# A change to a kernel

A Trainium2 kernel in Tile for eight cores. Each change is traced through the code before it is run; then its result is given, and at the end why.

## The inputs

From the reference program:

~~~python
D_MODEL = 1024
BATCH = 1
SEQ = 512
DEPTH = 1
CONV_WIDTH = D_MODEL
CONV_K = 3
RET_HEADS = 4
RET_QK_DIM = D_MODEL // RET_HEADS
RET_V_DIM = 2 * RET_QK_DIM
RET_QK = RET_HEADS * RET_QK_DIM
RET_V = RET_HEADS * RET_V_DIM
CHUNK = 128
ROPE_BASE = 10000.0
D_FF = -(-8 * D_MODEL // (3 * 256)) * 256
EPS = 1e-6
IN_SIZES = (CONV_WIDTH, CONV_WIDTH, CONV_WIDTH, RET_QK, RET_QK, RET_V, RET_V, D_MODEL, D_MODEL)
N_IN = sum(IN_SIZES)
kernel_name = "hybrid_shortconv_retention_gated_block"
_drawn_inputs = setup_float32
def setup_float32(seed: int = 0) -> dict:
    key = jax.random.key(0)
    ks = jax.random.split(key, 16)
    f32 = jnp.float32
    def normal(k, shape, scale):
        return jax.random.normal(k, shape, f32) * scale
    def gain(k, shape):
        return 1.0 + 0.05 * jax.random.normal(k, shape, f32)
    base_logit = jnp.log(2.0 ** (5.0 + jnp.arange(RET_HEADS, dtype=f32)) - 1.0)
    return {
        "x": jax.random.normal(ks[0], (BATCH, SEQ, D_MODEL), f32),
        "g_mix": gain(ks[1], (DEPTH, D_MODEL)),
        "w_in": normal(ks[2], (DEPTH, D_MODEL, N_IN), D_MODEL ** -0.5),
        "w_conv": normal(ks[3], (DEPTH, CONV_K, CONV_WIDTH), CONV_K ** -0.5),
        "dec_f": base_logit[None] + 0.01 * jax.random.normal(ks[4], (DEPTH, RET_HEADS), f32),
        "dec_b": base_logit[None] + 0.01 * jax.random.normal(ks[5], (DEPTH, RET_HEADS), f32),
        "g_ret": gain(ks[6], (DEPTH, RET_V)),
        "w_a_out": normal(ks[7], (DEPTH, CONV_WIDTH, D_MODEL), CONV_WIDTH ** -0.5),
        "w_r_out": normal(ks[8], (DEPTH, RET_V, D_MODEL), RET_V ** -0.5),
        "w_o": normal(ks[9], (DEPTH, D_MODEL, D_MODEL), D_MODEL ** -0.5),
        "g_ffn": gain(ks[10], (DEPTH, D_MODEL)),
        "w_ff_gate": normal(ks[11], (DEPTH, D_MODEL, D_FF), D_MODEL ** -0.5),
        "w_ff_up": normal(ks[12], (DEPTH, D_MODEL, D_FF), D_MODEL ** -0.5),
        "w_ff_down": normal(ks[13], (DEPTH, D_FF, D_MODEL), D_FF ** -0.5),
        "g_final": gain(ks[14], (D_MODEL,)),
    }
def setup_float32(seed=0):
    import zlib
    import numpy as np
    out = dict(_drawn_inputs(seed))
    spreads = {}
    factors = {'g_ret': 3.725}
    for name, (base, spread) in spreads.items():
        noise = np.random.default_rng([zlib.crc32(name.encode()), seed]).standard_normal(out[name].shape)
        drawn = base * np.exp(spread * noise) if base else spread * noise
        out[name] = __import__('jax').numpy.asarray(drawn.astype(out[name].dtype))
    for name, factor in factors.items():
        out[name] = (out[name] * factor).astype(out[name].dtype)
    return out
def setup_inputs():
    return {k: jnp.asarray(v).astype(jnp.bfloat16) for k, v in setup_float32(0).items()}
~~~

## The kernel

This version passes the check below.

~~~python
import numpy as np
import concourse.bass as bass
import concourse.tile as tile
from concourse import mybir
from concourse.libnrt import PhysicalAddress
from concourse.replica_groups import get_dma_mask_from_physical, logical_to_physical_core_id
BF = mybir.dt.bfloat16
F32 = mybir.dt.float32
ACT = mybir.ActivationFunctionType
OP = mybir.AluOpType
EPS = 1e-6
NWARM = 5
NSEM = 39
GROUPS = [list(range(8))]
XC, GB, GC, Q0, K0, V0, GS, GA, GR = 0, 1024, 2048, 3072, 4096, 5120, 7168, 9216, 10240
def input_shard_spec():
    return {}
def _rope_tables():
    d = 256
    freqs = 10000.0 ** (-np.arange(0, d, 2, dtype=np.float32) / d)
    ang = np.arange(512, dtype=np.float32)[:, None] * freqs[None, :]
    cs = np.stack([np.cos(ang).T, np.sin(ang).T], axis=1)
    return np.stack([cs / 16, cs])
def kernel(tc, ins, outs):
    nc = tc.nc
    out = outs[0]
    w_in = ins["w_in"]
    import ml_dtypes
    rope_d = nc.inline_tensor(_rope_tables().astype(ml_dtypes.bfloat16), name="rope_tab")
    pid = nc.sync.partition_id()
    vpid = nc.vector.partition_id()
    head = pid // 2
    par = pid % 2
    with (
        tc.sbuf_pool(name="cp", bufs=1) as cp,
        tc.sbuf_pool(name="wk", bufs=2) as wk,
        tc.psum_pool(name="pmm", bufs=6) as pmm,
        tc.psum_pool(name="psm", bufs=2) as psm,
        tc.manual_schedule(),
    ):
        def sb(shape, dt, name):
            return cp.tile(shape, dt, name=name)
        def rsqrt(o, mean_square):
            nc.gpsimd.tensor_scalar(o, mean_square, EPS, None, op0=OP.add)
            nc.gpsimd.tensor_tensor(o, o, mhalf[:, 0 : o.shape[-1]], op=OP.pow)
        qk = sb([128, 2, 2, 2, 256], BF, "qk")
        v_own, v_par = sb([128, 4, 256], BF, "v_own"), sb([128, 4, 256], BF, "v_par")
        gs_par = sb([128, 2, 256], BF, "gs_par")
        a_all = [sb([128, 8, 128], BF, f"a_all{h}") for h in range(2)]
        r_all = [sb([128, 4, 256], BF, "r_all00"), sb([128, 4, 256], BF, "r_all01"), sb([128, 4, 512], BF, "r_all1")]
        m_all = [[sb([128, 4, 128], BF, f"m_all{h}{m}") for m in range(2)] for h in range(2)]
        x2_all = sb([128, 2, 4, 4, 128], BF, "x2_all")
        x2o = sb([128, 2, 2, 128], BF, "x2o")
        ss_all = [sb([128, 8, 1], F32, f"ss_all{h}") for h in range(2)]
        f_all = [[sb([128, 8, 256], BF, f"f_all{h}{f}") for f in range(2)] for h in range(2)]
        fs_all = sb([128, 8, 3, 128], BF, "fs_all")
        o_all = [sb([128, 8, 128], BF, f"o_all{i}") for i in range(4)]
        os_all = [sb([128, 8, 1], F32, f"os_all{i}") for i in range(4)]
        shared = [t[:] for t in [qk, v_par, gs_par, *a_all, *r_all, *m_all[0], *m_all[1], x2_all, x2o, *ss_all, *f_all[0], *f_all[1], fs_all, *o_all, *os_all]]
        ld = nc.sync.dma_start
        ld2 = nc.scalar.dma_start
        dec = sb([128, 2, 4], BF, "dec")
        rows = sb([8, 128], BF, "rows")
        rows2 = sb([9, 128], BF, "rows2")
        ld2(out=rows[:], in_=ins["g_mix"][0, :].rearrange("(k p) -> k p", p=128))
        x_sb = sb([128, 4, 1024], BF, "x_sb")
        xv = ins["x"][0, :, :].rearrange("(t p) c -> p t c", p=128)
        def wtile(name, n, k=8):
            return sb([128, k, n], BF, name)
        def wload(t, src):
            ld(out=t, in_=src.rearrange("(k p) c -> p k c", p=128))
        wqk, wv, wgs = wtile("wqk", 256), wtile("wv", 256), wtile("wgs", 256)
        wxc, wgc, wgb = (wtile(n, 128) for n in ("wxc", "wgc", "wgb"))
        wga, wgr, wa, wr, wo = wtile("wga", 256), wtile("wgr", 256), wtile("wa", 256), wtile("wr", 256, 16), wtile("wo", 256)
        xo = sb([128, 2, 256], BF, "xo")
        wg, wu = (wtile(n, 256) for n in ("wg", "wu"))
        wgs2, wus2 = (wtile(n, 384) for n in ("wgs2", "wus2"))
        wd = wtile("wd", 128, 22)
        rope = sb([128, 2, 512], BF, "rope")
        gfin = sb([128, 128], BF, "gfin")
        for c in range(4):
            ld(out=x_sb[:, :, c * 256 : c * 256 + 256], in_=xv[:, :, c * 256 : c * 256 + 256])
            if c >= 2:
                i = c - 2
                wload(
                    wqk[:, 4 * i : 4 * i + 4, :],
                    w_in[0, i * 512 : i * 512 + 512, bass.ds(Q0 + head * 256 + par * 1024, 256)],
                )
        ld(out=rope[:], in_=rope_d[bass.ds(par, 1), :, :, :].rearrange("o p a s -> (o p) a s"))
        wload(wv[:], w_in[0, :, bass.ds(V0 + pid * 256, 256)])
        wload(wxc[:], w_in[0, :, bass.ds(XC + pid * 128, 128)])
        wload(wgs[:], w_in[0, :, bass.ds(GS + pid * 256, 256)])
        wload(wgc[:], w_in[0, :, bass.ds(GC + pid * 128, 128)])
        ld(out=rows2[0:2, :], in_=ins["g_ffn"][0, bass.ds(head * 256, 256)].rearrange("(k p) -> k p", p=128))
        ld(out=rows2[2:5, :], in_=ins["w_conv"][0, :, bass.ds(pid * 128, 128)])
        ld(out=rows2[5:9, :], in_=ins["g_ret"][0, bass.ds(head * 512, 512)].rearrange("(k p) -> k p", p=128))
        def cols256(w):
            return w[0, :, bass.ds(head * 256, 256)]
        quad, quarter = pid // 4, pid % 4
        def ff_cols(n, at, width=256):
            return ins[n][0, :, bass.ds(at, width)]
        ff_own = quad * 1408 + quarter * 256
        ff_shared = quad * 1408 + 1024
        wz = sb([128, 512], BF, "wz")
        nc.vector.memset(wz[:], 0.0)
        def keep_warm(n):
            ps = psm.tile([128, 512], F32, name="sm")
            for _ in range(n):
                nc.tensor.matmul(ps[:], lhsT=wz[:, 0:128], rhs=wz[:], start=True, stop=True)
        keep_warm(NWARM)
        ones_b = sb([128, 128], BF, "ones_b")
        nc.vector.memset(ones_b[:], 1.0)
        onesf = sb([128, 128], F32, "onesf")
        nc.vector.memset(onesf[:], 1.0)
        mhalf = sb([128, 4], F32, "mhalf")
        nc.vector.memset(mhalf[:], -0.5)
        epsc = sb([128, 1], F32, "epsc")
        nc.vector.memset(epsc[:], EPS)
        dif = sb([128, 896], F32, "dif")
        nc.gpsimd.iota(
            dif[:], pattern=[[1, 896]], base=-384, channel_multiplier=-1, allow_small_or_imprecise_dtypes=True
        )
        nc.gpsimd.dma_start(out=dec[:, 0, :], in_=ins["dec_f"][0, :].partition_broadcast(128))
        nc.gpsimd.dma_start(out=dec[:, 1, :], in_=ins["dec_b"][0, :].partition_broadcast(128))
        dmid = dif[:, 384:512]
        identf = sb([128, 128], F32, "identf")
        nc.vector.tensor_scalar(identf[:], dmid, 0.0, None, op0=OP.is_equal)
        identt = sb([128, 128], BF, "identt")
        nc.vector.tensor_copy(identt[:], identf[:])
        ident = identt[:]
        ident2 = sb([128, 128], BF, "ident2")
        nc.vector.tensor_scalar(ident2[:], identf[:], 2.0, None, op0=OP.mult)
        lgt = sb([128, 2, 4], F32, "lgt")
        dummy = sb([128, 1], F32, "dummy")
        nc.scalar.activation(dummy[:], epsc[:], ACT.Softplus)
        dtab = sb([128, 896], BF, "dtab")
        lgh = sb([128, 3], F32, "lgh")
        dp = sb([128, 128], F32, "dp")
        dn_ = sb([128, 128], F32, "dn_")
        lgf, nb = lgh[:, 2:3], lgh[:, 1:2]
        with tc.collective(replica_groups=GROUPS, shared_outs=shared, sems=NSEM) as cc:
            sems = list(cc.sems)
            done = sems.pop(0)
            done_inc, sources = [0], []
            def bcast(dst, src, repeat=None, rearrange=None):
                s = sems.pop(0)
                inc = cc.remote_dma_broadcast_einops(
                    dst, src, remote_sem=s, repeat=repeat, rearrange=rearrange, local_sem=done
                )
                done_inc[0] += nc.gpsimd.remote_dma_broadcast_local_sem_inc
                sources.append(src)
                cc.wait_inc(s, inc, acquire=[dst])
            def to_partner(pick, acquire):
                s = sems.pop(0)
                n = 0
                for arm in tc.SwitchCoreId([mybir.EngineType.Pool], n=128):
                    me = int(arm.logical) % 8
                    phys = logical_to_physical_core_id(int(arm.logical) - me + (me ^ 1))
                    pa = PhysicalAddress.from_phys(phys)
                    mask = get_dma_mask_from_physical(arm.pa.phys, phys)
                    n = bin(mask).count("1")
                    dst, src = pick(me)
                    cc.remote_dma(
                        dst, src, remote_sem=s, pid=pa.pnc, routing_id=arm.pa.rid, dma_engine_mask=mask, local_sem=done
                    )
                    sources.append(src)
                done_inc[0] += n
                cc.wait_inc(s, n, acquire=acquire)
            def to_half(pick, acquire):
                s = sems.pop(0)
                for arm in tc.SwitchCoreId([mybir.EngineType.Pool], n=128):
                    me = int(arm.logical) % 8
                    peers = []
                    for d in (2, 4, 6):
                        phys = logical_to_physical_core_id(int(arm.logical) - me + (me ^ d))
                        peers.append((get_dma_mask_from_physical(arm.pa.phys, phys), PhysicalAddress.from_phys(phys)))
                    free, sends = 0xFFFF, []
                    dst, src = pick(me)
                    for mask, pa in sorted(peers, key=lambda m: bin(m[0]).count("1")):
                        own = [e for e in range(16) if (mask & free) >> e & 1]
                        own = sorted(own, key=lambda e: e // 4 % 2)[:4]
                        assert len(own) == 4
                        mask = sum(1 << e for e in own)
                        free &= ~mask
                        sends.append(
                            bass.RemoteDMATransfer(
                                src=bass.Src(src),
                                dst=bass.Dst(dst, rid=arm.pa.rid, pnc=pa.pnc, write_sem=s.sem),
                                dma_engine_mask=mask,
                            )
                        )
                    cc.remote_dma_fused(sends, local_sem=done)
                    sources.append(src)
                done_inc[0] += 12
                cc.wait_inc(s, 12, acquire=acquire)
            cols = sb([128, 17], F32, "cols")
            ptc = psm.tile([128, 8], BF, name="sm")
            nc.tensor.transpose(ptc[:], rows[:], ident[0:8, 0:8])
            nc.vector.tensor_copy(cols[:, 0:8], ptc[:])
            hT = sb([128, 8, 512], BF, "hT")
            def transpose_x(k):
                pt = pmm.tile([128, 512], BF, name="mm")
                for t in range(4):
                    nc.tensor.transpose(
                        pt[:, t * 128 : t * 128 + 128], x_sb[:, t, k * 128 : k * 128 + 128], ident
                    )
                if k % 2 == 0:
                    nc.vector.tensor_scalar(hT[:, k, :], pt[:], cols[:, k : k + 1], None, op0=OP.mult)
                else:
                    nc.scalar.activation(hT[:, k, :], pt[:], ACT.Copy, scale=cols[:, k : k + 1])
            def proj_qk(j, i):
                for k in range(4 * i, 4 * i + 4):
                    nc.tensor.matmul(
                        ps_qk[j][:],
                        lhsT=wqk[:, k, j * 128 : j * 128 + 128],
                        rhs=hT[:, k, :],
                        start=(k == 0),
                        stop=(k == 7),
                    )
            for k in range(6):
                transpose_x(k)
            nc.scalar.activation(lgt[:], dec[:], ACT.Softplus, scale=-1.0)
            ps_qk = [pmm.tile([128, 512], F32, name="mm") for _ in range(2)]
            proj_qk(0, 0)
            for k in (6, 7):
                transpose_x(k)
            proj_qk(1, 0)
            proj_qk(0, 1)
            proj_qk(1, 1)
            def proj_T(w, between=None):
                ps = pmm.tile([128, 512], F32, name="mm")
                for k in range(8):
                    if between is not None and k == between[0]:
                        between[1]()
                    nc.tensor.matmul(ps[:], lhsT=w[:, k, :], rhs=hT[:, k, :], start=(k == 0), stop=(k == 7))
                return ps
            def proj_tok(w, t, o):
                for k in range(8):
                    nc.tensor.matmul(
                        o,
                        lhsT=hT[:, k, t * 128 : t * 128 + 128],
                        rhs=w[:, k, :],
                        start=(k == 0),
                        stop=(k == 7),
                    )
            nrm = sb([128, 2, 512], BF, "nrm")
            rn = sb([128, 2, 512], BF, "rn")
            junk = [t[:].rearrange("p i s -> p (i s)") for t in (nrm, rn)]
            msx = sb([128, 4], F32, "msx")
            rsx = sb([128, 4], F32, "rsx")
            rsx2 = sb([128, 4], F32, "rsx2")
            em = sb([128, 4], F32, "em")
            def sum_sq(t):
                if t % 2 == 0:
                    nc.scalar.activation(
                        junk[0], x_sb[:, t, :], ACT.Square, scale=1.0 / 32, accum_out=msx[:, t : t + 1]
                    )
                else:
                    nc.vector.scalar_tensor_tensor(
                        junk[1],
                        x_sb[:, t, :],
                        1.0 / 1024,
                        x_sb[:, t, :],
                        op0=OP.mult,
                        op1=OP.mult,
                        accum_out=msx[:, t : t + 1],
                    )
            nc.vector.tensor_copy(lgh[:, 0:2], lgt[:, :, bass.ds(vpid // 2, 1)].rearrange("p a o -> p (a o)"))
            nc.vector.tensor_scalar(lgh[:, 2:3], lgh[:, 0:1], -1.0, None, op0=OP.mult)
            nc.gpsimd.tensor_scalar(dp[:], dmid, 0.0, lgf, op0=OP.max, op1=OP.mult)
            nc.gpsimd.tensor_scalar(dn_[:], dmid, 0.0, nb, op0=OP.min, op1=OP.mult)
            nc.gpsimd.tensor_tensor(dp[:], dp[:], dn_[:], op=OP.add)
            for t in (0, 1, 3):
                sum_sq(t)
            raw = sb([128, 2, 512], BF, "raw")
            for j in range(2):
                nc.scalar.copy(raw[:, j, :], ps_qk[j][:])
            sum_sq(2)
            nc.scalar.activation(dummy[:], epsc[:], ACT.Exp)
            rsqrt(rsx[:], msx[:])
            pr = [[sb([128, 512], BF, f"pr{i}{j}") for j in range(2)] for i in range(2)]
            for i, j in ((0, 0), (1, 0), (1, 1), (0, 1)):
                nc.vector.tensor_tensor(pr[i][j][:], raw[:, j, :], rope[:, i, :], op=OP.mult)
            vpar = vpid % 2
            own = qk[:, bass.ds(vpar, 1), :, :, :].rearrange("p o h j s -> p (o h) j s")
            def halves(t):
                return t[:].rearrange("p (h s) -> p h s", h=2)
            nc.vector.tensor_tensor(own[:, :, 0, :], halves(pr[0][0]), halves(pr[1][1]), op=OP.subtract)
            nc.vector.tensor_tensor(own[:, :, 1, :], halves(pr[1][0]), halves(pr[0][1]), op=OP.add)
            nc.vector.tensor_copy(wgb[:, 0, 0:1], own[:, 0, 1, 0:1])
            to_partner(
                lambda me: (qk[:, 1, :, :, :], qk[:, 1, :, :, :])
                if me % 2
                else (qk[:, 0, 0, :, :], qk[:, 0, 1, :, :]),
                [qk[:]],
            )
            diag = sb([128, 4, 128], BF, "diag")
            for t in range(4):
                nc.vector.tensor_scalar(diag[:, t, :], ident, rsx[:, t : t + 1], None, op0=OP.mult)
            wload(wgb[:], w_in[0, :, bass.ds(GB + pid * 128, 128)])
            wload(wga[:], w_in[0, :, bass.ds(GA + head * 256, 256)])
            wload(wgr[:], w_in[0, :, bass.ds(GR + head * 256, 256)])
            wload(wa[:], cols256(ins["w_a_out"]))
            nc.vector.tensor_tensor(rsx2[:], rsx[:], rsx[:], op=OP.mult)
            nc.vector.tensor_scalar(em[:], msx[:], EPS, EPS, op0=OP.add, op1=OP.mult)
            for c in range(2):
                ps = pmm.tile([128, 2, 256], F32, name="mm")
                for i in range(2):
                    proj_tok(wv, 2 * c + i, ps[:, i, :])
                for i in range(2):
                    t = 2 * c + i
                    nc.scalar.activation(v_own[:, t, :], ps[:, i, :], ACT.Copy, scale=rsx2[:, t : t + 1])
                if c == 0:
                    nc.scalar.activation(dtab[:, 512:896], dif[:, 512:896], ACT.Exp, scale=lgf)
                    nc.scalar.activation(dtab[:, 0:384], dif[:, 0:384], ACT.Exp, scale=nb)
                    nc.scalar.activation(dtab[:, 384:512], dp[:], ACT.Exp)
            to_partner(lambda me: (v_par[:], v_own[:]), [v_par[:]])
            prb = psm.tile([128, 512], F32, name="sm")
            nc.tensor.matmul(prb[:], lhsT=ones_b[:], rhs=diag[:].rearrange("p t c -> p (t c)"), start=True, stop=True)
            rb = sb([128, 512], BF, "rb")
            rb2 = sb([128, 512], F32, "rb2")
            nc.scalar.activation(rb2[:], prb[:], ACT.Square)
            nc.scalar.copy(rb[:], prb[:])
            ptc = psm.tile([128, 10], BF, name="sm")
            nc.tensor.transpose(ptc[:, 0:9], rows2[:], ident[0:9, 0:9])
            nc.vector.tensor_copy(cols[:, 8:17], ptc[:, 0:9])
            hTo = wqk
            nc.vector.tensor_copy(hTo[:], hT[:, :, bass.ds(vpar * 256, 256)])
            rbo = sb([128, 256], BF, "rbo")
            nc.vector.tensor_copy(rbo[:], rb[:, bass.ds(vpar * 256, 256)])
            nc.vector.tensor_copy(xo[:], x_sb[:, bass.ds(vpar * 2, 2), bass.ds((vpid // 2) * 256, 256)])
            ps_x = proj_T(wxc)
            xcr = sb([128, 512], F32, "xcr")
            nc.vector.tensor_tensor(xcr[:], ps_x[:], rb2[:], op=OP.mult)
            nc.vector.tensor_copy(wr[:, 0, 0:1], xcr[:, 0:1])
            for i in range(2):
                wload(wr[:, 8 * i : 8 * i + 8, :], cols256(ins["w_r_out"])[i * 1024 : i * 1024 + 1024, :])
            sT = sb([128, 4, 256], BF, "sT")
            for g in range(2):
                ps = pmm.tile([128, 2, 256], F32, name="mm")
                for i in range(2):
                    for j in range(2):
                        nc.tensor.matmul(
                            ps[:, i, :],
                            lhsT=qk[:, 1, g, j, i * 128 : i * 128 + 128],
                            rhs=qk[:, 0, 0, j, :],
                            start=(j == 0),
                            stop=(j == 1),
                        )
                for i in range(2):
                    b = 2 * g + i
                    nc.vector.tensor_tensor(
                        sT[:, b, :], ps[:, i, :], dtab[:, bass.ds(vpar * 256 + (384 - 128 * b), 256)], op=OP.mult
                    )
            nc.vector.tensor_copy(wo[:, 0, 0:1], sT[:, 3, 0:1])
            wload(wo[:], cols256(ins["w_o"]))
            def pairs(t):
                return t[:].rearrange("p (c i s) -> p i c s", c=2, i=2)
            ps_c = proj_T(wgc)
            u = sb([128, 514], F32, "u")
            nc.vector.memset(u[:, 0:1], 0.0)
            nc.vector.memset(u[:, 513:514], 0.0)
            nc.vector.tensor_tensor(u[:, 1:513], ps_c[:], xcr[:], op=OP.mult)
            cv = sb([128, 512], F32, "cv")
            nc.scalar.activation(cv[:], u[:, 0:512], ACT.Copy, scale=cols[:, 10:11])
            nc.vector.scalar_tensor_tensor(cv[:], u[:, 1:513], cols[:, 11:12], cv[:], op0=OP.mult, op1=OP.add)
            nc.vector.scalar_tensor_tensor(cv[:], u[:, 2:514], cols[:, 12:13], cv[:], op0=OP.mult, op1=OP.add)
            nc.vector.tensor_tensor(cv[:], cv[:], rb[:], op=OP.mult)
            gs = sb([128, 4, 256], BF, "gs")
            for c in range(2):
                ps = pmm.tile([128, 2, 256], F32, name="mm")
                for i in range(2):
                    proj_tok(wgs, 2 * c + i, ps[:, i, :])
                for i in range(2):
                    t = 2 * c + i
                    nc.scalar.activation(gs[:, t, :], ps[:, i, :], ACT.Silu, scale=rsx[:, t : t + 1])
            def partner_half(me):
                o = 2 * (1 - me % 2)
                return gs_par[:], gs[:, o : o + 2, :]
            to_partner(partner_half, [gs_par[:]])
            nc.vector.tensor_copy(wg[:, 0, 0:1], gs[:, 3, 0:1])
            wload(wg[:], ff_cols("w_ff_gate", ff_own))
            wload(wu[:], ff_cols("w_ff_up", ff_own))
            def wd_load(lo, hi):
                ld(
                    out=wd[:, lo:hi, :],
                    in_=ins["w_ff_down"][0, lo * 128 : hi * 128, bass.ds(pid * 128, 128)].rearrange(
                        "(n p) c -> p n c", p=128
                    ),
                )
            wd_load(0, 5)
            st = sb([128, 2, 6], F32, "st")
            mv = sb([128, 2, 2], F32, "mv")
            rs = sb([128, 2], F32, "rs")
            nmr = sb([128, 2], F32, "nmr")
            rT = sb([128, 2, 4, 128], BF, "rT")
            gs_own = gs[:, bass.ds(vpar * 2, 2), :]
            em_own = em[:, bass.ds(vpar * 2, 2)]
            rets = []
            def retention(i):
                ret = pmm.tile([128, 512], F32, name="mm")
                for o, v in ((0, v_own), (256, v_par)):
                    for b in range(4):
                        nc.tensor.matmul(
                            ret[:, o : o + 256],
                            lhsT=sT[:, b, i * 128 : i * 128 + 128],
                            rhs=v[:, b, :],
                            start=(b == 0),
                            stop=(b == 3),
                        )
                nc.vector.bn_stats(st[:, i, :], ret[:])
                nc.vector.bn_aggr(mv[:, i, :], st[:, i, :])
                nc.vector.tensor_tensor(rs[:, i : i + 1], mv[:, i, 1:2], em_own[:, i : i + 1], op=OP.add)
                nc.gpsimd.tensor_tensor(rs[:, i : i + 1], rs[:, i : i + 1], mhalf[:, 0:1], op=OP.pow)
                rets.append(ret)
            def ret_norm(i):
                nc.vector.scalar_tensor_tensor(
                    nmr[:, i : i + 1], mv[:, i, 0:1], -1.0, rs[:, i : i + 1], op0=OP.mult, op1=OP.mult
                )
                nc.scalar.activation(
                    nrm[:, i, :], rets[i][:], ACT.Identity, bias=nmr[:, i : i + 1], scale=rs[:, i : i + 1]
                )
            retention(0)
            ret_norm(0)
            retention(1)
            def ret_gate(i):
                for o, g in ((0, gs_own), (256, gs_par)):
                    at = vpar * 256 if o == 0 else (1 - vpar) * 256
                    nc.vector.tensor_tensor(
                        rn[:, i, bass.ds(at, 256)], nrm[:, i, o : o + 256], g[:, i, :], op=OP.mult
                    )
            def ret_send(i):
                for g in range(2):
                    pt = psm.tile([128, 2, 128], BF, name="sm")
                    for e in range(2):
                        b = 2 * g + e
                        nc.tensor.transpose(pt[:, e, :], rn[:, i, b * 128 : b * 128 + 128], ident)
                    for e in range(2):
                        b = 2 * g + e
                        if g == 0:
                            nc.scalar.activation(rT[:, i, b, :], pt[:, e, :], ACT.Copy, scale=cols[:, 13 + b : 14 + b])
                        else:
                            nc.vector.tensor_scalar(
                                rT[:, i, b, :], pt[:, e, :], cols[:, 13 + b : 14 + b], None, op0=OP.mult
                            )
                parts = ((r_all[0], 0, 2), (r_all[1], 2, 4)) if i == 0 else ((r_all[2], 0, 4),)
                def src(lo, hi):
                    return rT[:, i, lo:hi, :].rearrange("p e s -> p (e s)")
                for r, lo, hi in parts:
                    nc.vector.tensor_copy(r[:, bass.ds(vpid // 2, 1), :].rearrange("p o s -> p (o s)"), src(lo, hi))
                for r, lo, hi in parts:
                    to_half(lambda me: (r[:, me // 2, :], src(lo, hi)), [r[:]])
            ret_gate(0)
            ret_norm(1)
            ps_b = proj_T(wgb)
            aT = sb([128, 2, 2, 128], BF, "aT")
            def conv_send(h):
                dup = wgs[:, 4 * h : 4 * h + 4, :]
                nc.vector.tensor_tensor(aT[:, h, :, :], pairs(ps_b)[:, h], pairs(cv)[:, h], op=OP.mult)
                nc.vector.tensor_copy(
                    dup, aT[:, h, :, :].rearrange("p c s -> p (c s)").unsqueeze(1).to_broadcast([128, 4, 256])
                )
                bcast(
                    a_all[h][:],
                    dup.rearrange("p d (c s) -> p (d c) s", c=2),
                    rearrange="R p S f -> S p R f"
                )
            ta = sb([128, 2, 2, 128], BF, "ta")
            tr = sb([128, 2, 2, 128], BF, "tr")
            def gate_mm(w, i):
                ps = pmm.tile([128, 2, 128], F32, name="mm")
                cs = slice(i * 128, i * 128 + 128)
                for m in range(2):
                    for k in range(8):
                        nc.tensor.matmul(
                            ps[:, m, :],
                            lhsT=w[:, k, m * 128 : m * 128 + 128],
                            rhs=hTo[:, k, cs],
                            start=(k == 0),
                            stop=(k == 7),
                        )
                return ps
            def gate_act(o, i, ps):
                cs = slice(i * 128, i * 128 + 128)
                nc.vector.tensor_tensor(
                    o[:, i, :, :], ps[:], rbo[:, cs].unsqueeze(1).to_broadcast([128, 2, 128]), op=OP.mult
                )
                nc.scalar.activation(o[:, i, :, :], o[:, i, :, :], ACT.Tanh, scale=0.5)
            def nat(c):
                return c // 2 + 2 * (c % 2)
            mT = sb([128, 2, 2, 128], BF, "mT")
            mas = [None, None]
            def y_a(i):
                ya = pmm.tile([128, 2, 128], F32, name="mm")
                for m in range(2):
                    for k in range(8):
                        nc.tensor.matmul(
                            ya[:, m, :],
                            lhsT=wa[:, k, m * 128 : m * 128 + 128],
                            rhs=a_all[i][:, k, :],
                            start=(k == 0),
                            stop=(k == 7),
                        )
                mas[i] = wk.tile([128, 2, 128], F32, name="ma")
                nc.vector.scalar_tensor_tensor(mas[i][:], ta[:, i, :, :], 1.0, ya[:], op0=OP.add, op1=OP.mult)
            def y_r_mm(i, ms):
                yr = {m: pmm.tile([128, 128], F32, name="mm") for m in ms}
                for g in range(2):
                    for m in ms:
                        for k in range(8):
                            d, b = k // 2, 2 * g + k % 2
                            r, at = (r_all[g], b - 2 * g) if i == 0 else (r_all[2], b)
                            nc.tensor.matmul(
                                yr[m][:],
                                lhsT=wr[:, 4 * d + b, m * 128 : m * 128 + 128],
                                rhs=r[:, d, at * 128 : at * 128 + 128],
                                start=(g == 0 and k == 0),
                                stop=(g == 1 and k == 7),
                            )
                return yr
            def y_r(i, m, after=None, yr=None):
                if yr is None:
                    yr = y_r_mm(i, (m,))[m]
                mr = wk.tile([128, 128], F32, name="mr")
                nc.vector.scalar_tensor_tensor(mr[:], tr[:, i, m, :], 1.0, yr[:], op0=OP.add, op1=OP.mult)
                if after is not None:
                    after(mr)
                nc.vector.tensor_tensor(mT[:, i, m, :], mas[i][:, m, :], mr[:], op=OP.add)
                nc.vector.tensor_copy(
                    m_all[i][m][:, bass.ds(vpid // 2, 1), :].rearrange("p o s -> p (o s)"), mT[:, i, m, :]
                )
                to_half(lambda me: (m_all[i][m][:, me // 2, :], mT[:, i, m, :]), [m_all[i][m][:]])
            x2g = sb([128, 2, 2, 128], BF, "x2g")
            x2T = pr[1][0][:].rearrange("p (m i s) -> p m i s", i=2, m=2)
            sq = pr[0][1][:].rearrange("p (i m s) -> p i m s", i=2, m=2)
            ssp = sb([128, 2], F32, "ssp")
            gh = sb([128, 2], F32, "gh")
            nc.vector.tensor_scalar(gh[:], cols[:, 8:10], 0.5, None, op0=OP.mult)
            def w_out(i):
                pos = [pmm.tile([128, 128], F32, name="mm") for _ in range(2)]
                for g in range(2):
                    for m in range(2):
                        ms = slice(m * 128, m * 128 + 128)
                        if g == 0:
                            nc.tensor.matmul(pos[m][:], lhsT=xo[:, i, ms], rhs=ident2[:], start=True, stop=False)
                        for k in range(4):
                            nc.tensor.matmul(
                                pos[m][:],
                                lhsT=wo[:, k * 2 + g, ms],
                                rhs=m_all[i][g][:, k, :],
                                start=False,
                                stop=(g == 1 and k == 3),
                            )
                for m in range(2):
                    nc.vector.tensor_scalar(x2g[:, i, m, :], pos[m][:], gh[:, m : m + 1], None, op0=OP.mult)
                    bcast(
                        x2_all[:, m].rearrange("p d n s -> p (d n) s")[:, i::2, :],
                        x2g[:, i, m, :],
                        repeat="R p f -> S p R f"
                    )
                    nc.scalar.activation(sq[:, i, m, :], pos[m][:], ACT.Square, scale=0.5 / 32)
                    nc.scalar.activation(x2T[:, m, i, :], pos[m][:], ACT.Copy, scale=0.5)
            def x2_stats(i):
                pss = psm.tile([128, 1], F32, name="sm")
                for m in range(2):
                    nc.tensor.matmul(pss[:], lhsT=sq[:, i, m, :], rhs=ones_b[:, 0:1], start=(m == 0), stop=(m == 1))
                nc.vector.tensor_scalar(ssp[:, i : i + 1], pss[:], EPS / 4, None, op0=OP.add)
                bcast(ss_all[i][:], ssp[:, i : i + 1], repeat="R p f -> S p R f")
            def x2_partner():
                nc.vector.tensor_copy(x2o[:, bass.ds(vpar, 1), :, :], x2T[:, bass.ds(vpar, 1), :, :])
                to_partner(lambda me: (x2o[:, me % 2, :, :], x2T[:, 1 - me % 2, :, :]), [x2o[:]])
            conv_send(0)
            ga = gate_mm(wga, 0)
            ret_send(0)
            ret_gate(1)
            nc.vector.tensor_copy(wd[:, 5, 0:1], rn[:, 1, 0:1])
            wd_load(5, 8)
            gate_act(ta, 0, ga)
            conv_send(1)
            gr = gate_mm(wgr, 0)
            ga = gate_mm(wga, 1)
            ret_send(1)
            nc.vector.tensor_copy(wd[:, 8, 0:1], rn[:, 1, 0:1])
            wd_load(8, 11)
            gate_act(tr, 0, gr)
            gate_act(ta, 1, ga)
            y_a(0)
            yrs = y_r_mm(0, (0, 1))
            y_r(0, 0, yr=yrs[0])
            y_r(0, 1, yr=yrs[1], after=lambda mr: nc.vector.tensor_copy(wus2[:, 0, 0:1], mr[:, 0:1]))
            wload(wus2[:], ff_cols("w_ff_up", ff_shared, 384))
            gate_act(tr, 1, gate_mm(wgr, 1))
            y_a(1)
            w_out(0)
            y_r(1, 0)
            x2_stats(0)
            y_r(1, 1, lambda mr: nc.vector.tensor_copy(wgs2[:, 0, 0:1], mr[:, 0:1]))
            wload(wgs2[:], ff_cols("w_ff_gate", ff_shared, 384))
            fT = wqk[:, 0:4, :].rearrange("p (f a) s -> p f (a s)", f=2)
            fsT = wqk[:, 4:6, :].rearrange("p a s -> p (a s)")[:, 0:384].rearrange("p (j s) -> p j s", j=3)
            rb4 = sb([128, 4, 128], F32, "rb4")
            dgs = [None, None]
            def x2_rms(h):
                s2 = wk.tile([128, 2], F32, name="s2")
                nc.vector.tensor_reduce(
                    s2[:],
                    ss_all[h][:].rearrange("p (d c) o -> p c (d o)", c=2),
                    axis=mybir.AxisListType.X,
                    op=OP.add,
                )
                nc.gpsimd.tensor_tensor(s2[:], s2[:], mhalf[:, 0:2], op=OP.pow)
                dg = wk.tile([128, 2, 128], BF, name="dg")
                for c in range(2):
                    nc.vector.tensor_scalar(dg[:, c, :], ident, s2[:, c : c + 1], None, op0=OP.mult)
                dgs[h] = dg
            def x2_rms_bcast(h):
                prb = psm.tile([128, 256], F32, name="sm")
                nc.tensor.matmul(
                    prb[:], lhsT=ones_b[:], rhs=dgs[h][:].rearrange("p c s -> p (c s)"), start=True, stop=True
                )
                pv = prb[:].rearrange("p (c s) -> p c s", c=2)
                nc.vector.tensor_copy(rb4[:, h : h + 3 : 2, :], pv)
            def gu_tile(h, w, f):
                ps = pmm.tile([128, 2, 128], F32, name="mm")
                for n in range(8):
                    m, d = n // 4, n % 4
                    nc.tensor.matmul(
                        ps[:],
                        lhsT=w[:, 2 * d + m, f * 128 : f * 128 + 128],
                        rhs=x2_all[:, m, d, h : h + 3 : 2, :],
                        start=(n == 0),
                        stop=(n == 7),
                    )
                return ps
            x2c = wv[:, 0:4, :].rearrange("p a (b s) -> p (a b) s", b=2)
            chunk = vpid % 4
            def gu_shared(w, between=None):
                ps = pmm.tile([128, 3, 128], F32, name="mm")
                for j in range(3):
                    if between is not None and j == 1:
                        between()
                    for n in range(8):
                        nc.tensor.matmul(
                            ps[:, j, :],
                            lhsT=w[:, n % 4 * 2 + n // 4, j * 128 : j * 128 + 128],
                            rhs=x2c[:, n, :],
                            start=(n == 0),
                            stop=(n == 7),
                        )
                return ps
            def act(rb, pg, pu, o, between=None):
                n = pg.shape[1]
                g1 = wk.tile([128, 3, 128], F32, name="g1")
                nc.vector.tensor_tensor(g1[:, 0:n], pg[:], rb, op=OP.mult)
                g2 = wk.tile([128, 3, 128], BF, name="g2")
                nc.scalar.activation(g2[:, 0:n], g1[:, 0:n], ACT.Silu)
                if between is not None:
                    between()
                u1 = wk.tile([128, 3, 128], BF, name="u1")
                nc.vector.tensor_tensor(u1[:, 0:n], pu[:], rb, op=OP.mult)
                nc.vector.tensor_tensor(o, u1[:, 0:n], g2[:, 0:n], op=OP.mult)
            def ff_own_act(h, f, pg, pu, between=None, send=True):
                fo = fT[:, f, h * 256 : h * 256 + 256]
                act(rb4[:, h : h + 3 : 2, :], pg, pu, fo.rearrange("p (c s) -> p c s", c=2), between)
                if send:
                    f_send(h, f)
            def f_send(h, f, lo=0, hi=256):
                bcast(f_all[h][f][:, :, lo:hi], fT[:, f, h * 256 + lo : h * 256 + hi], repeat="R p f -> S p R f")
            def ff_chunk():
                nc.vector.tensor_copy(
                    x2c.unsqueeze(1), x2_all[:].rearrange("p m d n s -> p n (m d) s")[:, bass.ds(chunk, 1)]
                )
            def ff_shared_act(pg, pu):
                act(rb4[:, bass.ds(chunk, 1), :].to_broadcast([128, 3, 128]), pg, pu, fsT)
                bcast(
                    fs_all[:].rearrange("p r j s -> p r (j s)"),
                    fsT.rearrange("p j s -> p (j s)"),
                    repeat="R p f -> S p R f",
                )
            p3s = [None, None]
            def down(h, t, f):
                if p3s[h] is None:
                    p3s[h] = [pmm.tile([128, 128], F32, name="mm") for _ in range(2)]
                ts = slice(t * 128, t * 128 + 128)
                p3 = p3s[h][t]
                if f == 0:
                    nc.tensor.matmul(p3[:], lhsT=x2o[:, t, h, :], rhs=ident, start=True, stop=False)
                tiles = []
                for r in range(8):
                    if f < 2:
                        tiles.append((f_all[h][f][:, r, ts], 11 * (r // 4) + r % 4 * 2 + f))
                    elif r < 6:
                        tiles.append((fs_all[:, r // 3 * 4 + h + 2 * t, r % 3, :], 11 * (r // 3) + 8 + r % 3))
                for e, (f_in, n) in enumerate(tiles):
                    nc.tensor.matmul(p3[:], lhsT=f_in, rhs=wd[:, n, :], start=False, stop=(f == 2 - h and e == len(tiles) - 1))
            o3 = pr[0][0][:].rearrange("p (i s) -> p i s", i=4)
            o3s = sb([128, 4], F32, "o3s")
            def columns_out(i):
                p3 = p3s[i // 2][i % 2][:]
                jk = wk.tile([128, 128], BF, name="jk")
                nc.scalar.activation(jk[:], p3, ACT.Square, scale=1.0 / 32, accum_out=o3s[:, i : i + 1])
                bcast(os_all[i][:], o3s[:, i : i + 1], repeat="R p f -> S p R f")
                nc.vector.tensor_tensor(o3[:, i, :], p3, gfin[:], op=OP.mult)
                bcast(o_all[i][:], o3[:, i, :], repeat="R p f -> S p R f")
            r3 = sb([128, 4], F32, "r3")
            osb = hT[:].rearrange("p (i a) s -> p i (a s)", i=4)
            def rms(i):
                j8 = wk.tile([128, 8], F32, name="j8")
                nc.scalar.activation(j8[:], os_all[i][:, :, 0], ACT.Copy, accum_out=r3[:, i : i + 1])
                nc.scalar.activation(r3[:, i : i + 1], r3[:, i : i + 1], ACT.Sqrt, bias=epsc[:])
            def inv(i):
                nc.vector.reciprocal(r3[:, i : i + 1], r3[:, i : i + 1])
            def scale_rows(i, lo=0, hi=8, act=0):
                dst = osb[:, i, :].rearrange("p (r c) -> p r c", c=128)
                m = lo + act
                if act:
                    nc.scalar.activation(dst[:, lo:m, :], o_all[i][:, lo:m, :], ACT.Copy, scale=r3[:, i : i + 1])
                if m < hi:
                    nc.vector.tensor_scalar(dst[:, m:hi, :], o_all[i][:, m:hi, :], r3[:, i : i + 1], None, op0=OP.mult)
                (nc.scalar if m == hi else nc.sync).dma_start(
                    out=out[0, nat(i) * 128 : nat(i) * 128 + 128, lo * 128 : hi * 128], in_=osb[:, i, lo * 128 : hi * 128]
                )
            x2_rms(0)
            p0 = gu_tile(0, wg, 0), gu_tile(0, wu, 0)
            w_out(1)
            x2_rms_bcast(0)
            p1 = []
            def first_half():
                p1.append(gu_tile(0, wg, 1))
                x2_stats(1)
            ff_own_act(0, 0, *p0, first_half)
            p1.append(gu_tile(0, wu, 1))
            ff_own_act(0, 1, *p1, ff_chunk)
            x2_partner()
            nc.vector.tensor_copy(wd[:, 11, 0:1], fT[:, 1, 0:1])
            wd_load(11, 22)
            ld(out=gfin[:], in_=ins["g_final"][bass.ds(pid * 128, 128)].partition_broadcast(128))
            x2_rms(1)
            p0 = [gu_tile(1, wg, 0)]
            ps = gu_shared(wgs2), gu_shared(wus2, lambda: x2_rms_bcast(1))
            ff_shared_act(*ps)
            p0.append(gu_tile(1, wu, 0))
            ff_own_act(1, 0, *p0)
            ff_own_act(1, 1, gu_tile(1, wg, 1), gu_tile(1, wu, 1), send=False)
            nc.scalar.activation(dummy[:], epsc[:], ACT.Sqrt)
            for f in range(3):
                down(0, 0, f)
            columns_out(0)
            for t in range(2):
                f_send(1, 1, t * 128, t * 128 + 128)
            rms(0)
            for f in range(3):
                down(0, 1, f)
            columns_out(1)
            inv(0)
            scale_rows(0)
            for t, f in ((0, 0), (0, 2), (1, 0), (0, 1)):
                down(1, t, f)
            rms(1)
            columns_out(2)
            inv(1)
            scale_rows(1)
            for f in (2, 1):
                down(1, 1, f)
            columns_out(3)
            rms(2)
            rms(3)
            inv(2)
            scale_rows(2)
            inv(3)
            scale_rows(3, 0, 5)
            scale_rows(3, 5, 8, act=3)
            cc.wait_inc(done, done_inc[0], acquire_for_writing=sources, block_collective=True)
~~~

## The check

Each version is built for the chip and then run in the instruction-level simulator with its race detector on. The run must end, and the outputs must be finite and agree with the reference within bounds. A version can fail by a data race, a semaphore race, a deadlock, NaN or inf, wrong values, a read of memory that it has not written, or a refusal by the build. The simulator fills memory that was never written with NaN and refuses most reads of bytes that still belong to an earlier tile. Tile gives a tile its slot at its first write; tiles of one tag take their slots in the order in which the code first writes them, while other ready work may be reordered; a deadlock over slots is found when the kernel is built.

## Change 1, to the kernel above

~~~diff
--- before.py
+++ after.py
@@ -43,17 +43,25 @@
         def rsqrt(o, mean_square):
             nc.gpsimd.tensor_scalar(o, mean_square, EPS, None, op0=OP.add)
             nc.gpsimd.tensor_tensor(o, o, mhalf[:, 0 : o.shape[-1]], op=OP.pow)
-        qk = sb([128, 2, 2, 2, 256], BF, "qk")
-        v_own, v_par = sb([128, 4, 256], BF, "v_own"), sb([128, 4, 256], BF, "v_par")
-        gs_par = sb([128, 2, 256], BF, "gs_par")
-        a_all = [sb([128, 8, 128], BF, f"a_all{h}") for h in range(2)]
-        r_all = [sb([128, 4, 256], BF, "r_all00"), sb([128, 4, 256], BF, "r_all01"), sb([128, 4, 512], BF, "r_all1")]
-        m_all = [[sb([128, 4, 128], BF, f"m_all{h}{m}") for m in range(2)] for h in range(2)]
-        x2_all = sb([128, 2, 4, 4, 128], BF, "x2_all")
-        x2o = sb([128, 2, 2, 128], BF, "x2o")
+        ex = sb([128, 25600], BF, "ex")
+        ex_at = [0]
+        def exb(**dims):
+            n = int(np.prod(list(dims.values())))
+            ex_at[0] += n
+            names = " ".join(dims)
+            return ex[:, ex_at[0] - n : ex_at[0]].rearrange(f"p ({names}) -> p {names}", **dims)
+        qk = exb(o=2, h=2, j=2, s=256)
+        v_own, v_par = sb([128, 4, 256], BF, "v_own"), exb(t=4, c=256)
+        gs_par = exb(t=2, c=256)
+        a_all = [exb(r=8, s=128) for _ in range(2)]
+        r_all = [exb(d=4, s=256), exb(d=4, s=256), exb(d=4, s=512)]
+        m_all = [[exb(d=4, s=128) for _ in range(2)] for _ in range(2)]
+        x2_all = exb(m=2, d=4, n=4, s=128)
+        x2o = exb(t=2, h=2, s=128)
         ss_all = [sb([128, 8, 1], F32, f"ss_all{h}") for h in range(2)]
-        f_all = [[sb([128, 8, 256], BF, f"f_all{h}{f}") for f in range(2)] for h in range(2)]
-        fs_all = sb([128, 8, 3, 128], BF, "fs_all")
+        f_all = [[exb(r=8, s=256), exb(r=8, s=256)], [exb(r=8, s=256), sb([128, 8, 256], BF, "f_all11")]]
+        fs_all = exb(r=8, j=3, s=128)
+        assert ex_at[0] == ex.shape[1]
         o_all = [sb([128, 8, 128], BF, f"o_all{i}") for i in range(4)]
         os_all = [sb([128, 8, 1], F32, f"os_all{i}") for i in range(4)]
         shared = [t[:] for t in [qk, v_par, gs_par, *a_all, *r_all, *m_all[0], *m_all[1], x2_all, x2o, *ss_all, *f_all[0], *f_all[1], fs_all, *o_all, *os_all]]
@@ -745,6 +753,8 @@
             nc.scalar.activation(dummy[:], epsc[:], ACT.Sqrt)
             for f in range(3):
                 down(0, 0, f)
+            seen = sb([1, 67], BF, "seen")
+            ld(out=seen[:], in_=ex[0:1, ::384])
             columns_out(0)
             for t in range(2):
                 f_send(1, 1, t * 128, t * 128 + 128)
~~~

### Trace

1. The diff by hunk.
   - Hunk 1a: a tile `ex` of `[128, 25600]` BF and a cutter `exb`, which hands out consecutive column ranges.
   - Hunk 1b: `qk`, `v_par`, `gs_par`, `a_all`, `r_all`, `m_all`, `x2_all` and `x2o` become views of `ex`. `v_own` and `ss_all` stay tiles.
   - Hunk 1c: three of the four `f_all` buffers and `fs_all` become views; `f_all[1][1]` stays a tile. An assert checks the total.
   - Hunk 2: after `down(0, 0, f)`, a new tile `seen` `[1, 67]` and a sync-queue DMA `ld(out=seen[:], in_=ex[0:1, ::384])`. No semaphore, PSUM tag or bank is altered.

2. Does the assert hold? The cuts in elements, with running ends: `qk` 2048 → 2048; `v_par` 1024 → 3072; `gs_par` 512 → 3584; `a_all` 2 × 1024 → 5632; `r_all` 1024 + 1024 + 2048 → 9728; `m_all` 4 × 512 → 11776; `x2_all` 4096 → 15872; `x2o` 512 → 16384; three `f_all` of 2048 → 22528; `fs_all` 3072 → 25600. The list order inside `f_all` does not change the sum. `assert ex_at[0] == ex.shape[1]` holds.

3. Are the views usable where the tiles were? `exb(o=2, h=2, j=2, s=256)` builds `p (o h j s) -> p o h j s`; every cut is contiguous, so strides are those of the old tile. `qk[:, bass.ds(vpar, 1), :, :, :]` still has five dims. `x2_all[:, m].rearrange("p d n s -> p (d n) s")` merges d (step 512) and n (step 128), which is regular. `t[:]` in `shared` works on a view as an index. All views keep 128 partitions from dim 0. Element offsets are the same on every core, so remote destinations name the same bytes. No shape fault appears.

4. Space. `ex` takes 51200 bytes per partition, and the buffers it replaces took 4096 + 2048 + 1024 + 4096 + 8192 + 4096 + 8192 + 1024 + 12288 + 6144 = 51200. The growth is `seen`, 134 bytes plus padding. Totals in bytes: `shared` tiles and `v_own` about 65728; loads, weights, `x_sb`, `rope` and `gfin` to about 146900; constants and tables to about 156200; `cols` through `pr` to about 174750; `diag` through `gs` to about 189600; `rT` through `rb4` to about 198900; `wk`, two slots of about 5416 bytes each, to about 209750. The Trainium skill's SBUF page gives about 208 KiB usable, that is 212992. Roughly 3 KiB remains, more than `seen` plus small paddings.

5. Can sharing one tile close a cycle of waits? Any extra ordering between views points from an earlier written access to a later one. Every core issues the same sequence, and each `cc.wait_inc` but the last, on `done`, answers a send that its peers issue at the same place. For example the first exchange, `to_partner` for `qk`, needs the partner's `own` writes. A middle exchange, `to_half` for `r_all[0]`, needs only earlier steps on the peers. The last one into `ex` is `f_send(1, 0)`. Extra order along the program can cost time; no backward edge follows from it.

6. The new read's extent. `ex[0:1, ::384]` takes columns 0, 384, 768, …, 66 × 384 = 25344. That is 67 elements, which matches `seen`, and 25344 < 25600, so it stays inside. A DMA from SBUF to SBUF issued from sync is legal; dtype BF to BF needs no cast. The last dim steps 768 bytes, so by the skill's DMA page it makes one descriptor per element, 67 of them: slow, far below the 65,535 limit. The printed lines do not show a builder that refuses such a step.

7. Is the read ordered against arrivals? Remote arrivals into `ex` before it: `qk`, `v_par`, `gs_par`, `a_all`, `r_all`, `m_all`, `x2_all`, `x2o`, `f_all[0][0]`, `f_all[0][1]`, `fs_all`, `f_all[1][0]`. Each has its `cc.wait_inc(..., acquire=[dst])` written earlier, with a destination that overlaps the read. `f_send(1, 1, ...)` comes after, and writes the separate tile `f_all11`; `o_all` and `os_all` are separate too. So no later remote write lands in the sampled bytes, and the race suspicion closes there.

8. Who wrote each sampled element on partition 0? From the back:
   - `fs_all` (22528–25599): `ff_shared_act` broadcasts 384 columns to all eight r.
   - `f_all` (16384–22527): `f_send(0, 0)`, `f_send(0, 1)` and `f_send(1, 0)` cover 256 columns for all r.
   - `x2o` (15872–16383): the local copy writes `ds(vpar, 1)` and the partner writes `x2o[:, me % 2]` with the opposite parity. Both t are covered.
   - `x2_all`: `w_out(0)` and `w_out(1)` cover `[:, 0::2]` and `[:, 1::2]` for both m.
   - `m_all` and `r_all`: the own slot `vpid // 2` is copied locally and the three peers at d = 2, 4, 6 fill the rest.
   - `a_all`, `gs_par`, `v_par`: full broadcasts or full partner copies.

9. `qk` is left (0–2047), sampled at 0, 384, 768, 1152, 1536 and 1920. Its strides are o 1024, h 512, j 256, s 1. Local writes go through `own = qk[:, bass.ds(vpar, 1), ...]`, with j = 0 and j = 1 both written for both h.
   - Even core: `own` is `qk[:, 0]`, columns 0–1023. The odd partner's arm is `(qk[:, 1, ...], qk[:, 1, ...])`, so columns 1024–2047 arrive. All six samples are written.
   - Odd core: `own` is `qk[:, 1]`, columns 1024–2047. The even partner's arm is `(qk[:, 0, 0, :, :], qk[:, 0, 1, :, :])`: destination `qk[:, 0, 0]`, columns 0–511, source the sender's h = 1 half. Nothing writes columns 512–1023 on the odd core.
   - Sample 2 is column 768 = o 0, h 1, j 1, s 0. On cores 1, 3, 5 and 7 it lies in that hole.

10. Could something else fill the hole? `acquire=[qk[:]]` names the whole view, but it only adds order and moves no bytes. The score matmuls read `rhs=qk[:, 0, 0, j, :]` and `lhsT=qk[:, 1, g, j, ...]`, which never touch `qk[:, 0, 1]`; that is why the earlier version never met the hole. No memset of `ex` or `qk` exists, and the views are disjoint, so no neighbour spills into 512–1023. The pool has `bufs=1` and `ex` keeps its own slot. The bytes hold the never-written fill.

11. Does it matter that `seen` is unused? Its value reaches no output, so wrong values or a NaN output do not follow. The DMA itself reads the never-written element, and the check fails a version for such a read.

12. Weighing. The total, shapes, space and ordering close. The hole at column 768 is met on all four odd cores under every schedule, since no instruction ever writes it. The forecast is a failure by a read of never-written memory at the `seen` load. A remaining doubt is whether an unused DMA read is reported, or reported as a NaN on the way.

Verdict before the run: it reads memory that it has not written, or goes out of bounds (chance of passing: 10 in 100).

### Result

The version read memory that it had not written, or went out of bounds.

~~~text
concourse.bass_interp.WorkerFailure: Worker process crashed during simulation: 8 (exit code 1)
Worker 8 raised RuntimeError: Attempt to read data for sbuf tensor ex_112 (id: 6) accessed memory that's partially uninitialized
~~~

## Trying a fix

Step 9 found it: `ex_112` is `ex`, and on odd cores sample 2 of `ex[0:1, ::384]` is column 768, which nothing writes. Worker 8 is likely core 7, counted from one. The repair writes `qk[:, 0, 1]` locally before `own`, leaving the exchange unchanged.

~~~diff
--- before.py
+++ after.py
@@ -291,4 +291,5 @@
                 nc.vector.tensor_tensor(pr[i][j][:], raw[:, j, :], rope[:, i, :], op=OP.mult)
             vpar = vpid % 2
+            nc.vector.memset(qk[:, 0, 1, :, :], 0.0)
             own = qk[:, bass.ds(vpar, 1), :, :, :].rearrange("p o h j s -> p (o h) j s")
             def halves(t):
~~~

The memset fills columns 512 to 1023 on every core. Even cores overwrite them through `own`, later on the same engine; odd cores receive only columns 0 to 511, so no arrival meets the memset. No semaphore, count or space changes. The other samples are covered by steps 8 and 9. The remaining risk is a race that the crash hid, between the wide read and an arrival, but each arrival's wait is written before the read. Chance of passing: 88 in 100.

The patched version passed the check.

The run confirms that writing `qk[:, 0, 1]` removes the reported fault: the unchanged sampling load completes without a race or an uninitialized read (the patched version was not run on a chip). The patch only quiets the check: on odd cores it gives a value to bytes that only the load into `seen` reads, and nothing reads `seen`, so no output depends on it. On even cores the memset is redundant, since `own` overwrites those bytes and must now follow it. The forecast's "odd cores receive only columns 0 to 511" holds for `qk` alone; they also receive other views of `ex`. The printed lines show no other unwritten sample.

## Why change 1 failed

The deciding rule, from the check's text and the message, is that a `dma_start`'s read of never-written SBUF bytes fails, even when the value read is unused. Before the change, the hole was protected because the score matmuls read only `qk[:, 0, 0, j, :]` and `qk[:, 1, g, j, ...]`.

On a chip (not run) stale bytes would enter `seen`, which nothing reads, so by the code only the checker objects.

The trace in hindsight. Step 9 decided it, and step 10 rightly found nothing else that fills the hole. The result settles the doubt left in step 12: an unused DMA read is reported as an uninitialized read, not as NaN. The patched version, with the same `ex` and the same load, also settles in the check that the space (step 4), the wait order (step 5) and the stepped last dim (step 6, where the builder's acceptance was left open) stand.

To carry over. When a new access reads more of a buffer than the earlier ones did, as when separately written buffers become views of one tile and a load samples the whole tile, check for each column it reads, on each core, which instruction or peer send writes it; an `acquire=` over a buffer does not show that all of it is filled.
